# A change to a kernel

A Trainium2 kernel in Tile. Each change is traced through the code before it is run; then its result is given, and at the end why.

## The inputs

From the reference program:

~~~python
D_MODEL = 1024
BATCH = 1
SEQ = 512
DEPTH = 1
D_SC = 512
SC_KERNEL = 3
D_POOL = 512
POOL_WINDOWS = (2, 4, 8, 16)
N_POOL_GROUPS = 4
POOL_GROUP = D_POOL // N_POOL_GROUPS
POOL_OUT_GROUP = D_MODEL // N_POOL_GROUPS
D_CONF = 512
CONF_KERNEL = 31
N_DIFF_HEADS = 4
DIFF_HEAD_DIM = 64
D_DIFF_QK = N_DIFF_HEADS * 2 * DIFF_HEAD_DIM
D_DIFF_V = N_DIFF_HEADS * 2 * DIFF_HEAD_DIM
Q_BLOCK = 128
N_BRANCHES = 4
N_IN = 3 * D_SC + D_POOL + 2 * D_CONF + 2 * D_DIFF_QK + D_DIFF_V + N_BRANCHES * D_MODEL
D_FF = 2816
FFN_KERNEL = 3
EPS = 1e-6
kernel_name = "hybrid_parallel_gated_mixers"
_first_inputs = setup_inputs
_narrow_inputs = setup_inputs
~~~

The reference program's inputs, by name, type and shape:

~~~text
x: float32 [1, 512, 1024]
mix_norm: float32 [1, 1024]
w_in: float32 [1, 1024, 8704]
sc_conv: float32 [1, 3, 512]
sc_out: float32 [1, 512, 1024]
pool_w: float32 [1, 4, 128, 256]
pool_scale: float32 [1, 1024]
conf_conv: float32 [1, 31, 512]
conf_conv_b: float32 [1, 512]
conf_ln_g: float32 [1, 512]
conf_ln_b: float32 [1, 512]
conf_out: float32 [1, 512, 1024]
q_norm: float32 [1, 64]
k_norm: float32 [1, 64]
lambda_q1: float32 [1, 64]
lambda_k1: float32 [1, 64]
lambda_q2: float32 [1, 64]
lambda_k2: float32 [1, 64]
diff_subln: float32 [1, 128]
diff_out: float32 [1, 512, 1024]
w_o: float32 [1, 1024, 1024]
ffn_norm: float32 [1, 1024]
ffn_up: float32 [1, 1024, 5632]
ffn_conv: float32 [1, 3, 5632]
ffn_down: float32 [1, 2816, 1024]
~~~

## The kernel

This version passes the check below.

~~~python
import math
from contextlib import ExitStack
import concourse.bass as bass
import concourse.tile as tile
from concourse import mybir
from concourse._compat import with_exitstack
from concourse.masks import make_identity
F32 = mybir.dt.float32
F32R = mybir.dt.float32r
AF = mybir.ActivationFunctionType
ALU = mybir.AluOpType
AX = mybir.AxisListType
P = 128
T = 512
D = 1024
KD = D // P
HEADS = 4
HD = 64
DFF = 2816
NP = DFF // P
WINDOWS = (2, 4, 8, 16)
CK = 31
EPS = 1e-6
LAM_INIT = 0.8 - 0.6 * math.exp(0.0)
CW = 1024
TW = T + CK - 1
UPC = CW // P
AHEAD = 2
STEP = 14
TAP_UNITS = 330
LAG = 14
NEG = -1.0e30
COLS = {}
_n = 0
for _name, _w in (
    ("mix_norm", 8), ("ffn_norm", 8), ("sc_conv", 12), ("conf_conv", 4 * CK), ("conf_b", 4),
    ("ln_g", 4), ("ln_b", 4), ("pool_scale", 8), ("q_norm", 1), ("k_norm", 1), ("subln", 1),
    ("lam", 4 * HD), ("ffn_conv", 3 * 2 * NP),
):
    COLS[_name] = _n
    _n += _w
NCOLS = _n
@with_exitstack
def hybrid_layer_kernel(ctx: ExitStack, tc: tile.TileContext, xT: bass.AP, w: bass.AP, cols: bass.AP, out: bass.AP):
    nc = tc.nc
    const = ctx.enter_context(tc.tile_pool(name="const", bufs=1))
    big = ctx.enter_context(tc.tile_pool(name="big", bufs=1))
    wp = ctx.enter_context(tc.tile_pool(name="wp", bufs=3))
    mid = ctx.enter_context(tc.tile_pool(name="mid", bufs=44))
    tmp = ctx.enter_context(tc.tile_pool(name="tmp", bufs=10))
    sm = ctx.enter_context(tc.tile_pool(name="sm", bufs=2))
    psum = ctx.enter_context(tc.tile_pool(name="psum", bufs=8, space=bass.MemoryType.PSUM))
    def bank(name):
        return psum.tile([P, T], F32, tag="bank", name=name)
    def t2(name, dt=F32):
        return tmp.tile([P, TW], dt, tag="tmp", name=name)[:, :T]
    def m2(name, dt=F32R):
        return mid.tile([P, TW], dt, tag="mid", name=name)[:, :T]
    def padded(name, n, pool=tmp, tag="tmp"):
        t = pool.tile([P, TW], F32, tag=tag, name=name)
        nc.gpsimd.memset(t[:, :n], 0.0)
        return t
    chunks = []
    n_chunks = w.shape[0]
    def load_chunk(pieces=1):
        c = len(chunks)
        raw = wp.tile([P, CW], F32, tag="raw", name=f"wr{c}", bufs=2)
        nc.sync.dma_start(raw, w[c])
        hi = wp.tile([P, CW], F32R, tag="whi", name=f"wh{c}", bufs=3)
        lo = wp.tile([P, CW], F32R, tag="wlo", name=f"wl{c}", bufs=3)
        for i in range(pieces):
            s = slice(i * CW // pieces, (i + 1) * CW // pieces)
            nc.scalar.copy(hi[:, s], raw[:, s])
            nc.vector.tensor_tensor(out=lo[:, s], in0=raw[:, s], in1=hi[:, s].bitcast(F32), op=ALU.subtract)
        chunks.append((hi, lo))
    events = []
    state = {"unit": 0}
    def at(u, f):
        events.append((u, len(events), f))
        events.sort(key=lambda e: e[:2])
    def after(d, f):
        at(state["unit"] + d, f)
    def unit(width=1):
        u = state["unit"]
        state["unit"] += width
        while events and events[0][0] <= u:
            events.pop(0)[2]()
        c, o = divmod(u, UPC)
        while len(chunks) <= min(c + AHEAD, n_chunks - 1):
            load_chunk()
        s = slice(o * P, (o + width) * P)
        return chunks[c][0][:, s], chunks[c][1][:, s]
    def mm3(ps, a, b, start, stop):
        nc.tensor.matmul(ps, a[0], b[0], start=start, stop=False)
        nc.tensor.matmul(ps, a[0], b[1], start=False, stop=False)
        nc.tensor.matmul(ps, a[1], b[0], start=False, stop=stop)
    def project(ps, act):
        n = len(act)
        for k in range(n):
            mm3(ps, unit(), act[k], k == 0, k == n - 1)
    def project_pair(names, act):
        n = len(act)
        pss = [bank(x) for x in names]
        ws = [[] for _ in names]
        for i, ps in enumerate(pss):
            for k in range(n):
                ws[i].append(unit())
                if k < n - 1:
                    mm3(ps, ws[i][k], act[k], k == 0, False)
        for i, ps in enumerate(pss):
            mm3(ps, ws[i][n - 1], act[n - 1], n == 1, True)
        return pss
    def split(src, name, scale=None, dst=None):
        hi, lo = dst or (m2(name + "h"), m2(name + "l"))
        if scale is None:
            nc.scalar.copy(hi, src)
            nc.vector.tensor_tensor(out=lo, in0=src, in1=hi.bitcast(F32), op=ALU.subtract)
        else:
            nc.scalar.activation(hi, src, AF.Copy, scale=scale)
            nc.vector.scalar_tensor_tensor(
                out=lo, in0=src, scalar=scale, in1=hi.bitcast(F32), op0=ALU.mult, op1=ALU.subtract)
        return hi, lo
    def tsplit(src, name):
        return split(src, name, dst=(t2(name + "h", F32R), t2(name + "l", F32R)))
    colt = const.tile([P, NCOLS], F32, name="colt")
    def col(name, i=0, n=1):
        o = COLS[name] + i
        return colt[:, o:o + n]
    nc.sync.dma_start(colt[:, :16], cols[:, :16])
    xt = [m2(f"x{k}", F32) for k in range(KD)]
    raw = []
    def raw_in(k):
        nc.sync.dma_start(xt[k], xT[k])
        raw.append(split(xt[k], f"raw{k}", scale=col("mix_norm", k)))
    raw_in(0)
    load_chunk(2)
    raw_in(1)
    load_chunk(2)
    raw_in(2)
    raw_in(3)
    load_chunk(2)
    raw_in(4)
    raw_in(5)
    raw_in(6)
    raw_in(7)
    nc.sync.dma_start(colt[:, 16:], cols[:, 16:])
    ones32 = const.tile([P, P], F32, name="ones32")
    nc.gpsimd.memset(ones32, 1.0)
    ones = const.tile([P, P], F32R, name="ones")
    nc.gpsimd.tensor_copy(ones, ones32)
    epsc = const.tile([P, 1], F32, name="epsc")
    nc.gpsimd.memset(epsc, EPS)
    ident = const.tile([P, P], F32, name="ident")
    make_identity(nc, ident)
    mask = const.tile([P, T], F32, name="mask")
    nc.gpsimd.memset(mask, 0.0)
    nc.gpsimd.affine_select(
        out=mask[:, T - P:], in_=mask[:, T - P:], pattern=[[-1, P]], base=0, channel_multiplier=1,
        compare_op=ALU.is_ge, fill=NEG)
    inv = const.tile([P, 16], F32, name="inv")
    for i in range(15):
        nc.gpsimd.memset(inv[:, i:i + 1], 1.0 / (i + 1))
    half = const.tile([P, 32], F32, name="half")
    nc.gpsimd.memset(half, -0.5)
    od = [big.tile([P, HEADS, T], F32R, name=f"od{i}") for i in range(2)]
    hs = big.tile([P, KD, 2, T], F32R, name="hs")
    def rsqrt(ps, scale, dst, name):
        v = t2(name + "v")
        nc.scalar.activation(v, ps, AF.Identity, scale=scale, bias=epsc)
        s = t2(name + "s")
        nc.scalar.activation(s, v, AF.Sqrt)
        nc.vector.reciprocal(dst, s)
        nc.vector.tensor_tensor(out=s, in0=dst, in1=dst, op=ALU.mult)
        nc.vector.scalar_tensor_tensor(out=s, in0=s, scalar=-0.5, in1=v, op0=ALU.mult, op1=ALU.mult)
        nc.vector.scalar_tensor_tensor(out=dst, in0=s, scalar=1.5, in1=dst, op0=ALU.add, op1=ALU.mult)
        return dst
    def rsqrt_small(sums, scale, n, name):
        v = sm.tile([P, 32], F32, tag="rv", name=f"{name}v")
        nc.vector.tensor_scalar(out=v[:, :n], in0=sums, scalar1=scale, scalar2=EPS, op0=ALU.mult, op1=ALU.add)
        r = sm.tile([P, 32], F32, tag="rr", name=f"{name}r")
        nc.gpsimd.tensor_tensor(out=r[:, :n], in0=v[:, :n], in1=half[:, :n], op=ALU.pow)
        return r
    def colsum(total, name):
        a = tsplit(total, name)
        ps = bank(name)
        nc.tensor.matmul(ps, ones, a[0], start=True, stop=False)
        nc.tensor.matmul(ps, ones, a[1], start=False, stop=True)
        return ps
    def add_square(total, src, first, name):
        q = total if first else t2(name)
        nc.scalar.activation(q, src, AF.Square)
        if not first:
            nc.vector.tensor_tensor(out=total, in0=total, in1=q, op=ALU.add)
    rs = const.tile([P, T], F32, name="rs")
    total = const.tile([P, T], F32, name="total")
    glus = [padded(f"glu{j}", CK - 1, mid, "mid") for j in range(4)]
    def conf_glu(j, pa, pg):
        g = t2(f"g{j}")
        nc.vector.tensor_tensor(out=g, in0=pg, in1=rs, op=ALU.mult)
        nc.scalar.activation(g, g, AF.Sigmoid)
        nc.vector.tensor_tensor(out=g, in0=g, in1=rs, op=ALU.mult)
        nc.vector.tensor_tensor(out=glus[j][:, CK - 1:], in0=pa, in1=g, op=ALU.mult)
    first = [bank(f"ca{i}") for i in range(4)]
    for k in range(KD):
        for ps in first:
            mm3(ps, unit(), raw[k], k == 0, k == KD - 1)
    for k in range(KD):
        add_square(total, xt[k], k == 0, f"sq{k}")
    rsqrt(colsum(total, "ss1"), 1.0 / D, rs, "r1")
    conf_glu(0, *first[:2])
    conf_glu(1, *first[2:])
    h = []
    def norm(k):
        t = t2(f"hn{k}")
        nc.vector.scalar_tensor_tensor(
            out=t, in0=xt[k], scalar=col("mix_norm", k), in1=rs, op0=ALU.mult, op1=ALU.mult)
        h.append(split(t, f"h{k}", dst=(hs[:, k, 0, :], hs[:, k, 1, :])))
    for j in range(2, 4):
        pa, pg = bank(f"pa{j}"), bank(f"pg{j}")
        project(pa, raw)
        project(pg, raw)
        if j == 2:
            for k in range(KD):
                norm(k)
        conf_glu(j, pa, pg)
    acc31 = [None] * 4
    def tap(j, i):
        wc = col("conf_conv", j * CK + i)
        if i == 0:
            acc31[j] = m2(f"cacc{j}", F32)
            nc.vector.tensor_scalar(
                out=acc31[j], in0=glus[j][:, :T], scalar1=wc, scalar2=col("conf_b", j), op0=ALU.mult, op1=ALU.add)
        else:
            nc.vector.scalar_tensor_tensor(
                out=acc31[j], in0=glus[j][:, i:i + T], scalar=wc, in1=acc31[j], op0=ALU.mult, op1=ALU.add)
    def time_major(name):
        pss = [bank(f"{name}{t}") for t in range(4)]
        for k in range(KD):
            wk = unit(4)
            for t in range(4):
                a = (h[k][0][:, t * P:(t + 1) * P], h[k][1][:, t * P:(t + 1) * P])
                mm3(pss[t], a, wk, k == 0, k == KD - 1)
        return pss
    def grouped(a):
        return a.rearrange("p (g d) -> p g d", d=HD)
    def qk_norm(name, pss):
        sums = sm.tile([P, 4, 8], F32, tag="sums", name=f"{name}ss")
        for t in range(4):
            q = t2(f"{name}q{t}")
            nc.scalar.activation(q, pss[t], AF.Square)
            nc.vector.tensor_reduce(out=sums[:, t, :], in_=grouped(q), op=ALU.add, axis=AX.X)
        r = rsqrt_small(sums.rearrange("p t g -> p (t g)"), 1.0 / HD, 32, name)
        rows = []
        for t in range(4):
            n = m2(f"{name}n{t}", F32)
            nc.vector.tensor_tensor(
                out=grouped(n), in0=grouped(pss[t]),
                in1=r[:, t * 8:(t + 1) * 8].unsqueeze(2).broadcast_to([P, 8, HD]), op=ALU.mult)
            rows.append(n)
        return rows
    def qk_heads(name, rows, gain):
        heads = []
        for i in range(HEADS):
            pt = bank(f"{name}T{i}")
            for t in range(4):
                nc.tensor.transpose(pt[:, t * P:(t + 1) * P], rows[t][:, i * P:(i + 1) * P], ident)
            heads.append(split(pt, f"{name}h{i}", scale=gain))
        return heads
    qg = const.tile([P, 1], F32, name="qg")
    nc.vector.tensor_scalar(out=qg, in0=col("q_norm"), scalar1=HD ** -0.5, scalar2=None, op0=ALU.mult)
    og = const.tile([P, 1], F32, name="og")
    nc.vector.tensor_scalar(out=og, in0=col("subln"), scalar1=1.0 - LAM_INIT, scalar2=None, op0=ALU.mult)
    lamt = t2("lamt")[:, :2 * HD].rearrange("p (a d) -> p a d", d=HD)
    lv = col("lam", 0, 4 * HD).rearrange("p (a d) -> p a d", d=HD)
    for i in range(2):
        nc.vector.tensor_tensor(out=lamt[:, i, :], in0=lv[:, 2 * i, :], in1=lv[:, 2 * i + 1, :], op=ALU.mult)
    lam2 = sm.tile([P, 2], F32, tag="lam2", name="lam2")
    nc.vector.tensor_reduce(out=lam2, in_=lamt, op=ALU.add, axis=AX.X)
    lam = const.tile([P, 1], F32, name="lamc")
    qrows = qk_norm("q", time_major("q"))
    kps = time_major("k")
    qT = qk_heads("q", qrows, qg)
    krows = qk_norm("k", kps)
    vps = time_major("v")
    kT = []
    after(2, lambda: kT.extend(qk_heads("k", krows, col("k_norm"))))
    v = [split(vps[t], f"v{t}") for t in range(4)]
    nc.scalar.activation(lam2, lam2, AF.Exp)
    nc.vector.tensor_tensor(out=lam, in0=lam2[:, 0:1], in1=lam2[:, 1:2], op=ALU.subtract)
    nc.vector.tensor_scalar(out=lam, in0=lam, scalar1=LAM_INIT, scalar2=None, op0=ALU.add)
    po = [None] * 4
    def scores(i, hd):
        n = (i + 1) * P
        qs = slice(i * P, n)
        sc = [bank(f"sc{i}{hd}{m}") for m in range(2)]
        for a, b, s0, s1 in ((0, 0, True, False), (0, 1, False, False), (1, 0, False, True)):
            for m in range(2):
                r = slice(m * HD, (m + 1) * HD)
                nc.tensor.matmul(sc[m][:, :n], qT[hd][a][r, qs], kT[hd][b][r, :n], start=s0, stop=s1)
        st = sm.tile([P, 4], F32, tag="st", name=f"st{i}{hd}")
        ps = []
        for m in range(2):
            p = t2(f"p{i}{hd}{m}")
            nc.vector.tensor_tensor_reduce(
                out=p[:, :n], in0=sc[m][:, :n], in1=mask[:, T - n:], scale=-1.0, scalar=-NEG, op0=ALU.add, op1=ALU.min,
                accum_out=st[:, m:m + 1])
            nc.scalar.activation(
                p[:, :n], p[:, :n], AF.Exp, bias=st[:, m:m + 1], scale=-1.0, accum_out=st[:, 2 + m:3 + m])
            ps.append(p)
        nc.vector.reciprocal(st[:, 2:4], st[:, 2:4])
        nc.vector.tensor_tensor(out=st[:, 3:4], in0=st[:, 3:4], in1=lam, op=ALU.mult)
        nc.scalar.activation(ps[1][:, :n], ps[1][:, :n], AF.Copy, scale=st[:, 3:4])
        nc.vector.scalar_tensor_tensor(
            out=ps[0][:, :n], in0=ps[0][:, :n], scalar=st[:, 2:3], in1=ps[1][:, :n],
            op0=ALU.mult, op1=ALU.subtract)
        after(LAG, lambda: values(i, hd, ps[0]))
    def values(i, hd, a):
        n = (i + 1) * P
        pt = bank(f"aT{i}{hd}")
        for j in range(i + 1):
            js = slice(j * P, (j + 1) * P)
            nc.tensor.transpose(pt[:, js], a[:, js], ident)
        at_ = tuple(x[:, :n] for x in (t2(f"ah{i}{hd}", F32R), t2(f"al{i}{hd}", F32R)))
        split(pt[:, :n], "", dst=at_)
        after(4, lambda: weighted(i, hd, at_))
    def weighted(i, hd, at_):
        if hd == 0:
            po[i] = bank(f"o{i}")
        vs = slice(hd * P, (hd + 1) * P)
        for j in range(i + 1):
            js = slice(j * P, (j + 1) * P)
            mm3(po[i][:, vs], (at_[0][:, js], at_[1][:, js]), (v[j][0][:, vs], v[j][1][:, vs]), j == 0, j == i)
        if hd == HEADS - 1:
            q = t2(f"oq{i}")
            nc.scalar.activation(q, po[i], AF.Square)
            so = sm.tile([P, HEADS], F32, tag="so", name=f"so{i}")
            nc.vector.tensor_reduce(out=so, in_=q.rearrange("p (g d) -> p g d", d=P), op=ALU.add, axis=AX.X)
            r = rsqrt_small(so, 1.0 / P, HEADS, f"or{i}")
            nc.vector.tensor_tensor(
                out=q.rearrange("p (g d) -> p g d", d=P), in0=po[i].rearrange("p (g d) -> p g d", d=P),
                in1=r[:, :HEADS].unsqueeze(2).broadcast_to([P, HEADS, P]), op=ALU.mult)
            after(LAG, lambda: turn(i, q))
    def turn(i, o):
        pt = bank(f"oT{i}")
        for hd in range(HEADS):
            hs_ = slice(hd * P, (hd + 1) * P)
            nc.tensor.transpose(pt[:, hs_], o[:, hs_], ident)
        ts = slice(i * P, (i + 1) * P)
        split(pt.rearrange("p (g d) -> p g d", d=P), "", scale=og, dst=(od[0][:, :, ts], od[1][:, :, ts]))
    u0 = state["unit"] + 8
    for i in range(4):
        for hd in range(HEADS):
            at(u0 + STEP * (i * HEADS + hd), lambda i=i, hd=hd: scores(i, hd))
    taps = [(j, i) for j in range(4) for i in range(CK)]
    u1, u2 = state["unit"], state["unit"] + TAP_UNITS
    for n, (j, i) in enumerate(taps):
        at(u1 + (u2 - u1) * n // len(taps), lambda j=j, i=i: tap(j, i))
    ysc = []
    def sc_in(j):
        pc = bank(f"c{j}")
        project(pc, h)
        c = t2(f"cs{j}")
        nc.scalar.copy(c, pc)
        px = bank(f"x{j}")
        project(px, h)
        u = padded(f"u{j}", 2)
        nc.vector.tensor_tensor(out=u[:, 2:2 + T], in0=px, in1=c, op=ALU.mult)
        nc.scalar.activation(c, u[:, 2:2 + T], AF.Copy, scale=col("sc_conv", j * 3 + 2))
        for i in (1, 0):
            nc.vector.scalar_tensor_tensor(
                out=c, in0=u[:, i:i + T], scalar=col("sc_conv", j * 3 + i), in1=c, op0=ALU.mult, op1=ALU.add)
        pb = bank(f"b{j}")
        project(pb, h)
        nc.vector.tensor_tensor(out=c, in0=pb, in1=c, op=ALU.mult)
        ysc.append(split(c, f"ysc{j}"))
    ypool = []
    def pool_in(g):
        win = WINDOWS[g]
        pp = bank(f"pi{g}")
        project(pp, h)
        x = padded(f"px{g}", 16)
        nc.scalar.copy(x[:, 16:16 + T], pp)
        cur, w2 = x, 1
        while w2 < win:
            nxt = tmp.tile([P, TW], F32, tag="tmp", name=f"ps{g}_{w2}")
            lo = 2 * w2 - 1
            nc.gpsimd.tensor_tensor(
                out=nxt[:, lo:16 + T], in0=cur[:, lo:16 + T], in1=cur[:, lo - w2:16 + T - w2], op=ALU.add)
            cur, w2 = nxt, 2 * w2
        o = t2(f"po{g}")
        nc.vector.scalar_tensor_tensor(
            out=o, in0=cur[:, 16:16 + T], scalar=1.0 / win, in1=x[:, 16:16 + T], op0=ALU.mult, op1=ALU.subtract)
        n = win - 1
        e = sm.tile([P, 16], F32, tag="edge", name=f"pe{g}")
        nc.vector.tensor_tensor(out=e[:, :n], in0=cur[:, 16:16 + n], in1=inv[:, :n], op=ALU.mult)
        nc.vector.tensor_tensor(out=o[:, :n], in0=e[:, :n], in1=x[:, 16:16 + n], op=ALU.subtract)
        ypool.append(split(o, f"yp{g}"))
    for j in range(4):
        sc_in(j)
    for g in range(4):
        pool_in(g)
    acc = [None] * KD
    merged = []
    def gate(m, name, keep=False):
        pg = bank(f"gt{name}{m}")
        project(pg, h)
        g = m2(f"sg{name}{m}", F32) if keep else t2(f"sg{name}{m}")
        nc.scalar.activation(g, pg, AF.Sigmoid)
        return g
    def merge(m, py, g, scale=None, first=False, last=False):
        o = m2(f"acc{m}", F32) if first else g
        if scale is None:
            nc.vector.tensor_tensor(out=o, in0=py, in1=g, op=ALU.mult)
        else:
            nc.vector.scalar_tensor_tensor(out=o, in0=py, scalar=scale, in1=g, op0=ALU.mult, op1=ALU.mult)
        if first:
            acc[m] = o
        else:
            nc.vector.tensor_tensor(out=acc[m], in0=acc[m], in1=o, op=ALU.add)
        if last:
            merged.append(split(acc[m], f"mg{m}"))
    def mixed(m, name, act):
        py = bank(f"y{name}{m}")
        project(py, act)
        return py
    for m in range(KD):
        py = mixed(m, "s", ysc)
        merge(m, py, gate(m, "s"), first=True)
    for m in range(KD):
        py = mixed(m, "p", [ypool[m // 2]])
        merge(m, py, gate(m, "p"), scale=col("pool_scale", m))
    ydiff = [(od[0][:, i, :], od[1][:, i, :]) for i in range(HEADS)]
    for m in range(KD):
        py = mixed(m, "d", ydiff)
        merge(m, py, gate(m, "d"))
    yconf = []
    gates = []
    def norm_mean():
        t = t2("cm")
        nc.vector.tensor_tensor(out=t, in0=acc31[0], in1=acc31[1], op=ALU.add)
        for j in (2, 3):
            nc.vector.tensor_tensor(out=t, in0=t, in1=acc31[j], op=ALU.add)
        mu = colsum(t, "mu")
        for j in range(4):
            nc.vector.scalar_tensor_tensor(
                out=acc31[j], in0=mu, scalar=-1.0 / 512, in1=acc31[j], op0=ALU.mult, op1=ALU.add)
            add_square(total, acc31[j], j == 0, f"cv{j}")
    def norm_out():
        rl = rsqrt(colsum(total, "var"), 1.0 / 512, t2("rl"), "rl")
        for j in range(4):
            a = acc31[j]
            nc.vector.tensor_tensor(out=a, in0=a, in1=rl, op=ALU.mult)
            nc.scalar.activation(a, a, AF.Silu, scale=col("ln_g", j), bias=col("ln_b", j))
            yconf.append(split(a, f"yc{j}"))
    for m in range(KD):
        if m == 2:
            while events:
                events.pop(0)[2]()
            norm_mean()
        if m == 4:
            norm_out()
        gates.append(gate(m, "c", True))
    for m in range(KD):
        merge(m, mixed(m, "c", yconf), gates[m], last=True)
    x1 = []
    for m in range(KD):
        x1.append(m2(f"x1{m}", F32))
        nc.sync.dma_start(x1[m], xT[m])
    x2 = []
    def wo_out(m, ps):
        nc.vector.tensor_tensor(out=x1[m], in0=ps, in1=x1[m], op=ALU.add)
        x2.append(split(x1[m], f"x2{m}", scale=col("ffn_norm", m), dst=(hs[:, m, 0, :], hs[:, m, 1, :])))
        add_square(total, x1[m], m == 0, f"sr{m}")
    pss = project_pair(["wo0", "wo1"], merged)
    for m in range(2):
        wo_out(m, pss[m])
    for m in range(2, KD):
        ps = bank(f"wo{m}")
        project(ps, merged)
        wo_out(m, ps)
    acts = []
    def ffn_conv(ps, p, half):
        u = padded(f"f{p}{half}", 2)
        nc.vector.tensor_tensor(out=u[:, 2:2 + T], in0=ps, in1=rs, op=ALU.mult)
        c = t2(f"fc{p}{half}")
        o = (half * NP + p) * 3
        nc.scalar.activation(c, u[:, 2:2 + T], AF.Copy, scale=col("ffn_conv", o + 2))
        for i in (1, 0):
            nc.vector.scalar_tensor_tensor(
                out=c, in0=u[:, i:i + T], scalar=col("ffn_conv", o + i), in1=c, op0=ALU.mult, op1=ALU.add)
        return c
    for p in range(NP):
        if p == 0:
            pss = project_pair(["fg0", "fu0"], x2)
            rsqrt(colsum(total, "ss2"), 1.0 / D, rs, "r2")
        else:
            pss = [bank(f"fg{p}"), bank(f"fu{p}")]
            for ps in pss:
                project(ps, x2)
        g = ffn_conv(pss[0], p, 0)
        nc.scalar.activation(g, g, AF.Silu)
        u = ffn_conv(pss[1], p, 1)
        nc.vector.tensor_tensor(out=g, in0=g, in1=u, op=ALU.mult)
        dst = (od[0][:, p, :], od[1][:, p, :]) if p < HEADS else None
        acts.append(split(g, f"a{p}", dst=dst))
    for m in range(KD):
        ps = bank(f"dn{m}")
        project(ps, acts)
        o = t2(f"out{m}")
        nc.vector.tensor_tensor(out=o, in0=ps, in1=x1[m], op=ALU.add)
        nc.sync.dma_start(out[m], o)
def _layout(x, mix_norm, w_in, sc_conv, sc_out, pool_w, pool_scale, conf_conv, conf_conv_b, conf_ln_g, conf_ln_b,
            conf_out, q_norm, k_norm, lambda_q1, lambda_k1, lambda_q2, lambda_k2, diff_subln, diff_out, w_o,
            ffn_norm, ffn_up, ffn_conv, ffn_down):
    import numpy as np
    f = np.float32
    xT = np.ascontiguousarray(np.asarray(x, f)[0].T.reshape(KD, P, T))
    def blocks(a):
        a = np.asarray(a, f)
        return a.reshape(a.shape[0] // P, P, a.shape[1] // P, P)
    w_in = np.asarray(w_in, f)[0]
    win = blocks(w_in)
    so, co, do, wo = (blocks(np.asarray(a, f)[0]) for a in (sc_out, conf_out, diff_out, w_o))
    up, dn = blocks(np.asarray(ffn_up, f)[0]), blocks(np.asarray(ffn_down, f)[0])
    pw = np.asarray(pool_w, f)[0]
    parts = []
    def tile_of(b, m):
        parts.extend(b[k, :, m, :] for k in range(b.shape[0]))
    for k in range(KD):
        parts.extend(win[k, :, m, :] for m in (16, 20, 17, 21))
    for j in range(2, 4):
        tile_of(win, 16 + j)
        tile_of(win, 20 + j)
    for c0 in (3072, 3584, 4096):
        parts.extend(w_in[k * P:(k + 1) * P, c0:c0 + 512] for k in range(KD))
    for j in range(4):
        for base in (4, 8, 0):
            tile_of(win, base + j)
    for g in range(4):
        tile_of(win, 12 + g)
    for br, outs in ((0, so), (1, None), (3, do), (2, None)):
        for m in range(KD):
            if br == 2:
                tile_of(win, 36 + br * 8 + m)
                continue
            if outs is None:
                parts.append(pw[m // 2][:, (m % 2) * P:(m % 2 + 1) * P])
            else:
                tile_of(outs, m)
            tile_of(win, 36 + br * 8 + m)
    for m in range(KD):
        tile_of(co, m)
    for m in range(KD):
        tile_of(wo, m)
    for p in range(NP):
        tile_of(up, p)
        tile_of(up, NP + p)
    for m in range(KD):
        tile_of(dn, m)
    stream = np.concatenate(parts, axis=1)
    w = np.ascontiguousarray(stream.reshape(P, -1, CW).transpose(1, 0, 2))
    def chan(v):
        v = np.asarray(v, f)
        return v.reshape(-1, P).T
    def taps(c):
        c = np.asarray(c, f)[0]
        return c.reshape(c.shape[0], -1, P).transpose(2, 1, 0).reshape(P, -1)
    def twice(v):
        v = np.asarray(v, f)[0]
        return np.concatenate([v, v])[:, None]
    lam = np.concatenate([np.asarray(a, f)[0] for a in (lambda_q1, lambda_k1, lambda_q2, lambda_k2)])
    cols = np.concatenate([
        chan(mix_norm), chan(ffn_norm), taps(sc_conv), taps(conf_conv), chan(conf_conv_b), chan(conf_ln_g),
        chan(conf_ln_b), chan(pool_scale), twice(q_norm), twice(k_norm), chan(diff_subln),
        np.broadcast_to(lam, (P, lam.size)), taps(ffn_conv)], axis=1)
    return {"xT": xT, "w": w, "cols": np.ascontiguousarray(cols)}
def kernel(**inputs):
    import numpy as np
    import concourse.bacc as bacc
    from concourse.bass_utils import run_bass_kernel_spmd
    arrays = _layout(**inputs)
    nc = bacc.Bacc("TRN2", target_bir_lowering=False, num_devices=1)
    args = [
        nc.dram_tensor(n, a.shape, mybir.dt.from_np(a.dtype), kind="ExternalInput").ap() for n, a in arrays.items()]
    args.append(nc.dram_tensor("outT", (KD, P, T), F32, kind="ExternalOutput").ap())
    with tile.TileContext(nc) as tc:
        hybrid_layer_kernel(tc, *args)
    r = run_bass_kernel_spmd(nc, [arrays], core_ids=[0])
    o = np.asarray(r.results[0]["outT"])
    return np.ascontiguousarray(o.reshape(D, T).T)[None]
~~~

## The check

Each version is built for the chip and then run in the instruction-level simulator with its race detector on. The run must end, and the outputs must be finite and agree with the reference within bounds. A version can fail by a data race, a semaphore race, a deadlock, NaN or inf, wrong values, a read of memory that it has not written, or a refusal by the build. The simulator fills memory that was never written with NaN and refuses most reads of bytes that still belong to an earlier tile. Tile gives a tile its slot at its first write; tiles of one tag take their slots in the order in which the code first writes them, while other ready work may be reordered; a deadlock over slots is found when the kernel is built. The race detector takes semaphore waits and drains, with what follows from them, as order. Queue order serves between TensorE's matmuls and transposes, except in the row-tile case below; on another engine it does not order a compute instruction's write after an earlier compute instruction's read, whatever the distance. It also counts as data races, when nothing orders them, two engines on one PSUM bank and 32-partition quadrant, reads included; two matmuls from different row tiles of one tiling mode into one bank and quadrant; and two Pool instructions in which different Q7 cores both read or both write the same 16 partitions, the cores being counted from each operand's start partition. A wait on an engine's compute instruction covers its earlier compute instructions. Most reads of SBUF or PSUM bytes last written under another tensor's name are refused, padding included.

## Change 1, to the kernel above

~~~diff
--- before.py
+++ after.py
@@ -27,7 +27,17 @@
 UPC = CW // P
 AHEAD = 2
 STEP = 14
-TAP_UNITS = 330
+TAP0 = 32
+TAP1 = 500
+VLAG = 6
+OLAG = 8
+WARM = 8
+NLAG = 6
+ALAG = 8
+HP = 50
+RLAG = 4
+QLAG = 20
+MANUAL = []
 LAG = 14
 NEG = -1.0e30
 COLS = {}
@@ -40,15 +50,16 @@
     COLS[_name] = _n
     _n += _w
 NCOLS = _n
+NG = 16
 @with_exitstack
 def hybrid_layer_kernel(ctx: ExitStack, tc: tile.TileContext, xT: bass.AP, w: bass.AP, cols: bass.AP, out: bass.AP):
     nc = tc.nc
     const = ctx.enter_context(tc.tile_pool(name="const", bufs=1))
     big = ctx.enter_context(tc.tile_pool(name="big", bufs=1))
     wp = ctx.enter_context(tc.tile_pool(name="wp", bufs=3))
-    mid = ctx.enter_context(tc.tile_pool(name="mid", bufs=44))
+    mid = ctx.enter_context(tc.tile_pool(name="mid", bufs=36))
     tmp = ctx.enter_context(tc.tile_pool(name="tmp", bufs=10))
-    sm = ctx.enter_context(tc.tile_pool(name="sm", bufs=2))
+    sm = ctx.enter_context(tc.tile_pool(name="sm", bufs=4))
     psum = ctx.enter_context(tc.tile_pool(name="psum", bufs=8, space=bass.MemoryType.PSUM))
     def bank(name):
         return psum.tile([P, T], F32, tag="bank", name=name)
@@ -62,16 +73,23 @@
         return t
     chunks = []
     n_chunks = w.shape[0]
+    early = []
+    def fetch(c, pieces=1):
+        raw = wp.tile([P, CW], F32, tag="raw", name=f"wr{c}", bufs=2)
+        for i in range(pieces):
+            s = slice(i * CW // pieces, (i + 1) * CW // pieces)
+            nc.sync.dma_start(raw[:, s], w[c][:, s])
+        return raw
     def load_chunk(pieces=1):
         c = len(chunks)
-        raw = wp.tile([P, CW], F32, tag="raw", name=f"wr{c}", bufs=2)
-        nc.sync.dma_start(raw, w[c])
+        raw = early.pop(0) if early else fetch(c)
         hi = wp.tile([P, CW], F32R, tag="whi", name=f"wh{c}", bufs=3)
         lo = wp.tile([P, CW], F32R, tag="wlo", name=f"wl{c}", bufs=3)
-        for i in range(pieces):
-            s = slice(i * CW // pieces, (i + 1) * CW // pieces)
-            nc.scalar.copy(hi[:, s], raw[:, s])
-            nc.vector.tensor_tensor(out=lo[:, s], in0=raw[:, s], in1=hi[:, s].bitcast(F32), op=ALU.subtract)
+        with tc.high_priority(HP):
+            for i in range(pieces):
+                s = slice(i * CW // pieces, (i + 1) * CW // pieces)
+                nc.scalar.copy(hi[:, s], raw[:, s])
+                nc.vector.tensor_tensor(out=lo[:, s], in0=raw[:, s], in1=hi[:, s].bitcast(F32), op=ALU.subtract)
         chunks.append((hi, lo))
     events = []
     state = {"unit": 0}
@@ -122,32 +140,50 @@
         return hi, lo
     def tsplit(src, name):
         return split(src, name, dst=(t2(name + "h", F32R), t2(name + "l", F32R)))
-    colt = const.tile([P, NCOLS], F32, name="colt")
+    gains = const.tile([P, NG], F32, name="gains")
+    colt = const.tile([P, NCOLS - NG], F32, name="colt")
     def col(name, i=0, n=1):
         o = COLS[name] + i
-        return colt[:, o:o + n]
-    nc.sync.dma_start(colt[:, :16], cols[:, :16])
-    xt = [m2(f"x{k}", F32) for k in range(KD)]
-    raw = []
-    def raw_in(k):
-        nc.sync.dma_start(xt[k], xT[k])
-        raw.append(split(xt[k], f"raw{k}", scale=col("mix_norm", k)))
-    raw_in(0)
-    load_chunk(2)
-    raw_in(1)
-    load_chunk(2)
-    raw_in(2)
-    raw_in(3)
-    load_chunk(2)
-    raw_in(4)
-    raw_in(5)
-    raw_in(6)
-    raw_in(7)
-    nc.sync.dma_start(colt[:, 16:], cols[:, 16:])
+        return gains[:, o:o + n] if o < NG else colt[:, o - NG:o - NG + n]
     ones32 = const.tile([P, P], F32, name="ones32")
     nc.gpsimd.memset(ones32, 1.0)
     ones = const.tile([P, P], F32R, name="ones")
-    nc.gpsimd.tensor_copy(ones, ones32)
+    nc.scalar.copy(ones, ones32)
+    od = [big.tile([P, HEADS, T], F32R, name=f"od{i}") for i in range(2)]
+    hs = big.tile([P, KD, 2, T], F32R, name="hs")
+    at_ = [big.tile([P, 4, T], F32R, name=f"at{i}") for i in range(2)]
+    xt = [od[k // 4][:, k % 4, :].bitcast(F32) for k in range(KD)]
+    raw = []
+    total = const.tile([P, T], F32, name="total")
+    def raw_in(k):
+        raw.append(split(xt[k], f"raw{k}", scale=col("mix_norm", k)))
+    nc.sync.dma_start(gains, cols[:, :NG])
+    nc.sync.dma_start(xt[0], xT[0])
+    early.append(fetch(0, 2))
+    nc.sync.dma_start(xt[1], xT[1])
+    early.append(fetch(1))
+    nc.sync.dma_start(od[0][:, 2:4, :].bitcast(F32), xT[2:4].rearrange("k p t -> p k t"))
+    nc.sync.dma_start(od[1].bitcast(F32), xT[4:8].rearrange("k p t -> p k t"))
+    zeros = t2("zeros", F32R)
+    nc.vector.memset(zeros.bitcast(F32), 0.0)
+    warm = psum.tile([P, T], F32, tag="bank", name="warm")
+    for i in range(WARM):
+        nc.tensor.matmul(warm, zeros[:, :P], zeros, start=True, stop=True)
+    def add_square(total, src, first, name, eng=None):
+        q = total if first else t2(name)
+        nc.scalar.activation(q, src, AF.Square)
+        if not first:
+            (eng or nc.vector).tensor_tensor(out=total, in0=total, in1=q, op=ALU.add)
+    with tc.manual_schedule(engines={mybir.EngineType.Activation, mybir.EngineType.DVE}):
+        raw_in(0)
+        load_chunk(2)
+        raw_in(1)
+        load_chunk(2)
+        for k in range(2):
+            add_square(total, xt[k], k == 0, f"sq{k}", nc.gpsimd)
+    nc.sync.dma_start(colt, cols[:, NG:])
+    if MANUAL:
+        ctx.enter_context(tc.manual_schedule(engines={getattr(mybir.EngineType, e) for e in MANUAL}))
     epsc = const.tile([P, 1], F32, name="epsc")
     nc.gpsimd.memset(epsc, EPS)
     ident = const.tile([P, P], F32, name="ident")
@@ -162,14 +198,12 @@
         nc.gpsimd.memset(inv[:, i:i + 1], 1.0 / (i + 1))
     half = const.tile([P, 32], F32, name="half")
     nc.gpsimd.memset(half, -0.5)
-    od = [big.tile([P, HEADS, T], F32R, name=f"od{i}") for i in range(2)]
-    hs = big.tile([P, KD, 2, T], F32R, name="hs")
     def rsqrt(ps, scale, dst, name):
         v = t2(name + "v")
         nc.scalar.activation(v, ps, AF.Identity, scale=scale, bias=epsc)
         s = t2(name + "s")
-        nc.scalar.activation(s, v, AF.Sqrt)
-        nc.vector.reciprocal(dst, s)
+        nc.scalar.activation(s, v, AF.Ln)
+        nc.scalar.activation(dst, s, AF.Exp, scale=-0.5)
         nc.vector.tensor_tensor(out=s, in0=dst, in1=dst, op=ALU.mult)
         nc.vector.scalar_tensor_tensor(out=s, in0=s, scalar=-0.5, in1=v, op0=ALU.mult, op1=ALU.mult)
         nc.vector.scalar_tensor_tensor(out=dst, in0=s, scalar=1.5, in1=dst, op0=ALU.add, op1=ALU.mult)
@@ -186,13 +220,9 @@
         nc.tensor.matmul(ps, ones, a[0], start=True, stop=False)
         nc.tensor.matmul(ps, ones, a[1], start=False, stop=True)
         return ps
-    def add_square(total, src, first, name):
-        q = total if first else t2(name)
-        nc.scalar.activation(q, src, AF.Square)
-        if not first:
-            nc.vector.tensor_tensor(out=total, in0=total, in1=q, op=ALU.add)
     rs = const.tile([P, T], F32, name="rs")
-    total = const.tile([P, T], F32, name="total")
+    rsT = const.tile([P, 4], F32, name="rsT")
+    rs2T = const.tile([P, 4], F32, name="rs2T")
     glus = [padded(f"glu{j}", CK - 1, mid, "mid") for j in range(4)]
     def conf_glu(j, pa, pg):
         g = t2(f"g{j}")
@@ -201,14 +231,30 @@
         nc.vector.tensor_tensor(out=g, in0=g, in1=rs, op=ALU.mult)
         nc.vector.tensor_tensor(out=glus[j][:, CK - 1:], in0=pa, in1=g, op=ALU.mult)
     first = [bank(f"ca{i}") for i in range(4)]
+    def input_norm():
+        ps = bank("ss1")
+        for t in range(4):
+            nc.tensor.matmul(ps[:, t:t + 1], total[:, t * P:(t + 1) * P], ones32[:, :1], start=True, stop=True)
+        r = rsqrt_small(ps[:, :4], 1.0 / D, 4, "r1")
+        nc.vector.tensor_copy(rsT, r[:, :4])
+        nc.vector.scalar_tensor_tensor(
+            out=rs2T, in0=rsT, scalar=1.0 / HD, in1=rsT, op0=ALU.mult, op1=ALU.mult)
+        after(RLAG, spread_norm)
+    def spread_norm():
+        pb = bank("rsb")
+        for t in range(4):
+            nc.tensor.matmul(
+                pb[:, t * P:(t + 1) * P], rsT[:, t:t + 1].broadcast_to([P, P]), ident, start=True, stop=True)
+        nc.scalar.copy(rs, pb)
+        conf_glu(0, *first[:2])
+        conf_glu(1, *first[2:])
     for k in range(KD):
+        if k >= 2:
+            raw_in(k)
+            add_square(total, xt[k], k == 0, f"sq{k}", nc.gpsimd)
         for ps in first:
             mm3(ps, unit(), raw[k], k == 0, k == KD - 1)
-    for k in range(KD):
-        add_square(total, xt[k], k == 0, f"sq{k}")
-    rsqrt(colsum(total, "ss1"), 1.0 / D, rs, "r1")
-    conf_glu(0, *first[:2])
-    conf_glu(1, *first[2:])
+    input_norm()
     h = []
     def norm(k):
         t = t2(f"hn{k}")
@@ -219,10 +265,9 @@
         pa, pg = bank(f"pa{j}"), bank(f"pg{j}")
         project(pa, raw)
         project(pg, raw)
-        if j == 2:
-            for k in range(KD):
-                norm(k)
         conf_glu(j, pa, pg)
+    for k in range(KD):
+        after(NLAG * k, lambda k=k: norm(k))
     acc31 = [None] * 4
     def tap(j, i):
         wc = col("conf_conv", j * CK + i)
@@ -238,25 +283,30 @@
         for k in range(KD):
             wk = unit(4)
             for t in range(4):
-                a = (h[k][0][:, t * P:(t + 1) * P], h[k][1][:, t * P:(t + 1) * P])
+                a = (raw[k][0][:, t * P:(t + 1) * P], raw[k][1][:, t * P:(t + 1) * P])
                 mm3(pss[t], a, wk, k == 0, k == KD - 1)
         return pss
     def grouped(a):
         return a.rearrange("p (g d) -> p g d", d=HD)
     def qk_norm(name, pss):
-        sums = sm.tile([P, 4, 8], F32, tag="sums", name=f"{name}ss")
+        rows = []
         for t in range(4):
             q = t2(f"{name}q{t}")
             nc.scalar.activation(q, pss[t], AF.Square)
-            nc.vector.tensor_reduce(out=sums[:, t, :], in_=grouped(q), op=ALU.add, axis=AX.X)
-        r = rsqrt_small(sums.rearrange("p t g -> p (t g)"), 1.0 / HD, 32, name)
-        rows = []
+            sums = sm.tile([P, 8], F32, tag="sums", name=f"{name}ss{t}")
+            nc.vector.tensor_reduce(out=sums, in_=grouped(q), op=ALU.add, axis=AX.X)
+            nc.vector.tensor_scalar(
+                out=sums, in0=sums, scalar1=rs2T[:, t:t + 1], scalar2=EPS, op0=ALU.mult, op1=ALU.add)
+            nc.gpsimd.tensor_tensor(out=sums, in0=sums, in1=half[:, :8], op=ALU.pow)
+            rows.append(sums)
+        def apply(t):
+            n = m2(f"{name}n{t}", F32)
+            nc.vector.scalar_tensor_tensor(
+                out=grouped(n), in0=grouped(pss[t]), scalar=rsT[:, t:t + 1],
+                in1=rows[t].unsqueeze(2).broadcast_to([P, 8, HD]), op0=ALU.mult, op1=ALU.mult)
+            rows[t] = n
         for t in range(4):
-            n = m2(f"{name}n{t}", F32)
-            nc.vector.tensor_tensor(
-                out=grouped(n), in0=grouped(pss[t]),
-                in1=r[:, t * 8:(t + 1) * 8].unsqueeze(2).broadcast_to([P, 8, HD]), op=ALU.mult)
-            rows.append(n)
+            after(ALAG + 2 * t, lambda t=t: apply(t))
         return rows
     def qk_heads(name, rows, gain):
         heads = []
@@ -277,18 +327,20 @@
     lam2 = sm.tile([P, 2], F32, tag="lam2", name="lam2")
     nc.vector.tensor_reduce(out=lam2, in_=lamt, op=ALU.add, axis=AX.X)
     lam = const.tile([P, 1], F32, name="lamc")
+    taps = [(j, i) for j in range(4) for i in range(CK)]
+    u1, u2 = state["unit"] + TAP0, state["unit"] + TAP1
+    for n, (j, i) in enumerate(taps):
+        at(u1 + (u2 - u1) * n // len(taps), lambda j=j, i=i: tap(j, i))
     qrows = qk_norm("q", time_major("q"))
-    kps = time_major("k")
-    qT = qk_heads("q", qrows, qg)
-    krows = qk_norm("k", kps)
+    qT, kT = [], []
+    after(QLAG, lambda: qT.extend(qk_heads("q", qrows, qg)))
+    krows = qk_norm("k", time_major("k"))
+    after(QLAG, lambda: kT.extend(qk_heads("k", krows, col("k_norm"))))
     vps = time_major("v")
-    kT = []
-    after(2, lambda: kT.extend(qk_heads("k", krows, col("k_norm"))))
-    v = [split(vps[t], f"v{t}") for t in range(4)]
+    v = [split(vps[t], f"v{t}", scale=rsT[:, t:t + 1]) for t in range(4)]
     nc.scalar.activation(lam2, lam2, AF.Exp)
     nc.vector.tensor_tensor(out=lam, in0=lam2[:, 0:1], in1=lam2[:, 1:2], op=ALU.subtract)
     nc.vector.tensor_scalar(out=lam, in0=lam, scalar1=LAM_INIT, scalar2=None, op0=ALU.add)
-    po = [None] * 4
     def scores(i, hd):
         n = (i + 1) * P
         qs = slice(i * P, n)
@@ -320,41 +372,30 @@
         for j in range(i + 1):
             js = slice(j * P, (j + 1) * P)
             nc.tensor.transpose(pt[:, js], a[:, js], ident)
-        at_ = tuple(x[:, :n] for x in (t2(f"ah{i}{hd}", F32R), t2(f"al{i}{hd}", F32R)))
-        split(pt[:, :n], "", dst=at_)
-        after(4, lambda: weighted(i, hd, at_))
-    def weighted(i, hd, at_):
-        if hd == 0:
-            po[i] = bank(f"o{i}")
+        split(pt[:, :n].rearrange("p (j q) -> p j q", q=P), "",
+              dst=tuple(x[:, :i + 1, i * P:n] for x in at_))
+        if i == 3:
+            after(VLAG, lambda: weighted(hd))
+    def weighted(hd):
+        po = bank(f"o{hd}")
         vs = slice(hd * P, (hd + 1) * P)
-        for j in range(i + 1):
-            js = slice(j * P, (j + 1) * P)
-            mm3(po[i][:, vs], (at_[0][:, js], at_[1][:, js]), (v[j][0][:, vs], v[j][1][:, vs]), j == 0, j == i)
-        if hd == HEADS - 1:
-            q = t2(f"oq{i}")
-            nc.scalar.activation(q, po[i], AF.Square)
-            so = sm.tile([P, HEADS], F32, tag="so", name=f"so{i}")
-            nc.vector.tensor_reduce(out=so, in_=q.rearrange("p (g d) -> p g d", d=P), op=ALU.add, axis=AX.X)
-            r = rsqrt_small(so, 1.0 / P, HEADS, f"or{i}")
-            nc.vector.tensor_tensor(
-                out=q.rearrange("p (g d) -> p g d", d=P), in0=po[i].rearrange("p (g d) -> p g d", d=P),
-                in1=r[:, :HEADS].unsqueeze(2).broadcast_to([P, HEADS, P]), op=ALU.mult)
-            after(LAG, lambda: turn(i, q))
-    def turn(i, o):
-        pt = bank(f"oT{i}")
-        for hd in range(HEADS):
-            hs_ = slice(hd * P, (hd + 1) * P)
-            nc.tensor.transpose(pt[:, hs_], o[:, hs_], ident)
-        ts = slice(i * P, (i + 1) * P)
-        split(pt.rearrange("p (g d) -> p g d", d=P), "", scale=og, dst=(od[0][:, :, ts], od[1][:, :, ts]))
+        for j in range(4):
+            q = slice(j * P, T)
+            mm3(po[:, q], (v[j][0][:, vs], v[j][1][:, vs]), (at_[0][:, j, q], at_[1][:, j, q]), j == 0, j == 3)
+        q = t2(f"oq{hd}")
+        nc.scalar.activation(q, po, AF.Square)
+        a = tsplit(q, f"oq{hd}")
+        after(OLAG, lambda: head_out(hd, po, a))
+    def head_out(hd, po, a):
+        ps = bank(f"os{hd}")
+        nc.tensor.matmul(ps, ones, a[0], start=True, stop=False)
+        nc.tensor.matmul(ps, ones, a[1], start=False, stop=True)
+        r = rsqrt(ps, 1.0 / P, t2(f"or{hd}"), f"or{hd}")
+        nc.vector.scalar_tensor_tensor(out=r, in0=po, scalar=og, in1=r, op0=ALU.mult, op1=ALU.mult)
+        split(r, "", dst=(od[0][:, hd, :], od[1][:, hd, :]))
     u0 = state["unit"] + 8
-    for i in range(4):
-        for hd in range(HEADS):
-            at(u0 + STEP * (i * HEADS + hd), lambda i=i, hd=hd: scores(i, hd))
-    taps = [(j, i) for j in range(4) for i in range(CK)]
-    u1, u2 = state["unit"], state["unit"] + TAP_UNITS
-    for n, (j, i) in enumerate(taps):
-        at(u1 + (u2 - u1) * n // len(taps), lambda j=j, i=i: tap(j, i))
+    for n in range(16):
+        at(u0 + STEP * n, lambda n=n: scores(n % 4, n // 4))
     ysc = []
     def sc_in(j):
         pc = bank(f"c{j}")
~~~

### Trace

1. The diff, hunk by hunk.
 - Constants: `TAP_UNITS` is replaced by TAP0/TAP1 and several lags; `NG = 16`.
 - Pools: `mid` goes from 44 to 36 slots, `sm` from 2 to 4.
 - `fetch`/`early` take over the raw chunk DMA; the hi/lo split sits in `high_priority`.
 - `colt` splits into `gains` (16 columns) and the rest.
 - `ones` is copied on ScalarE.
 - `od` and `hs` move up, a new `at_` is added, and `xt` becomes F32 views of `od`.
 - Eight warm-up matmuls use `zeros` and a bank `warm`.
 - `add_square` gains an engine argument.
 - `rsqrt` uses Ln and Exp.
 - `input_norm`/`spread_norm` replace the colsum of `total`; `rsT` and `rs2T` are new.
 - `norm` runs as events, and `time_major` reads `raw`.
 - `qk_norm` works per tile, with deferred `apply`.
 - Scores run head by head; `weighted` produces the transposed output; `head_out` replaces `turn`.

2. SBUF space. A mid slot is 542*4 = 2168 bytes, 2176 if padded to 32. Eight fewer save 17408 bytes. `at_` adds 2*4*512*4 = 16384. The sm tags go from about 2*544 = 1088 to 4*416 = 1664 bytes, adding 576. `gains` is taken out of `colt`, and `rsT`, `rs2T` add about 64. The net is about -384 bytes, so space closes.

3. Chunks. `early` holds wr0 and wr1, both raw slots. Two `load_chunk(2)` calls pop them; the first `unit()` has len(chunks)=2 <= 2 and fetches chunk 2. The order holds, and both hi/lo halves are written before use.

4. Are `xt` bytes in `od` overwritten before their last read? The last reader is `norm(7)`. Units reach 64 after the conf projections, so norms fall at 64..106. The first `head_out` for head 0 comes after scores n=3 at 210, values 224, weighted 230, head_out 238. Each access goes through the same `od` tiles, so Tile orders the reuse. It closes.

5. New operands. `total[:, t*P:(t+1)*P]` against `ones32[:, :1]` gives one fp32 column per t; each start clears bits over the bank, but the four columns never accumulate, and the Trainium skill's PSUM page says that only bits are cleared, not data. The rsT broadcast against `ident` gives rs along time on every partition. Pool reads `total`, `q`, `v`, `half` and `sums`, all SBUF. `zeros` is written by memset through an F32 view and read as F32R; no printed line refuses that, and zero needs no rounding.

6. Arithmetic. Raw q is rs times short of h@W, so the mean square needs rs²/HD: `rs2T` supplies it, EPS follows, the power is -0.5, and `apply` multiplies by `rsT`. v is scaled by `rsT[:, t:t+1]`. These agree with the reference form.

7. `at_` and `po`. `values(i)` writes rows 0..i, column block i; `weighted` reads row j, columns j*128..511, that is blocks i >= j, all written by the four values calls of that head. The j=0 start covers all 512 columns, so later j add onto set bits. Head 0's values end at 224, weighted is at 230, and head 1's first values come at 238. It closes.

8. PSUM in the q/k/v phase. q holds 4 banks and k takes 4 at unit 96. q's apply events run at 104..110, emitted by unit 112, so the four banks are free for the transposes at 116. The same happens for k at 136..144 against kT at 148 and v's four. It closes at 8.

9. Mid slots, early part: raw 16, glu 4, cacc0, q rows 4, qT 8 = 33 at unit 116. At 148, v's loop has passed raw[0..4], freeing 10; q rows are freed; with k rows and kT the count is 16-10+4+1+8+4+8 = 31. With v at 160: 4+1+8+8+8 = 29.

10. Middle part. Scores of head hd end at 210, 266, 322, 378, freeing 4 slots each. At 288 the demand is heads 2,3: 8, v 8, glu 3, cacc 2, ysc 8, ypool 8 = 37, one more than 36. Does that lock? The 37th tile is the lo of yp3; its slot comes from scores n=11 at 322, which needs only tmp, psum and sm. Until then py0, py1, py2, pg2 and two score banks make 6. Other ready work passes, so this is a stall.

11. The same again at 336: head 3's 4, v 8, glu 2, cacc 3, ysc 8, ypool 8, acc0..2 = 36, so acc3 waits for scores n=15 at 378. Then py3..py6, py7, pg7 and two score banks are exactly 8, and tmp holds four gates, one pending p and two new p, 7 of 10. It can proceed.

12. End of the mixers: acc 8, gates 8, yconf 8 = 24; cacc's 4 are consumed in `norm_out`, traced before the last four gates. Each final merge adds a pair and frees a gate and an acc, so this closes. Later merged 16 and x1 8 make 24.

13. FFN, untouched by the diff but drawing on the shrunken pool. `x1.append(m2(f"x1{m}", F32))` holds 8 mid slots, read last by `in1=x1[m]` in the down loop. In the FFN loop, `dst = (od[0][:, p, :], od[1][:, p, :]) if p < HEADS else None` puts p=0..3 into `od`; `acts.append(split(g, f"a{p}", dst=dst))` takes two mid slots for each p=4..21. NP = 2816/128 = 22, so 18*2 = 36. Together 8+36 = 44, exactly the old `bufs=44`. The pool now has 36.

14. Can slots come back in time? After x1, 28 remain: p=4..17 fill them. p=18's hi tile needs a slot. Merged, yconf, acc and gates are already released and counted as free. An acts slot is freed only after `project(ps, acts)` for m=7, since every dn m reads all 22 pairs. An x1 slot is freed only after the add of its m, which needs a complete dn bank, including k=18..21. dn0 therefore waits for a18, which waits for a slot held by x1 or a4..a17, which wait for dn. Unlike steps 10 and 11, no other ready work breaks the cycle.

15. Weighing. The warm-up operand of step 5 is only a possible objection. The stalls of steps 10 and 11 resolve. The cycle of step 14 is certain on every schedule, because 44 tiles must be live at once in 36 slots. The forecast is a slot deadlock found when the kernel is built.

Verdict before the run: it deadlocks (chance of passing: 3 in 100).

### Result

The version deadlocked.

~~~text
DeadlockException: Deadlock detected!
Tile a18h_5856 (needed by I-5858, InstTensorCopy from kernel.py::134) is waiting for a slot of tag 'mid' of pool 'mid' (bufs=36); all of that tag's slots are held by a10h_5200, a10l_5201, a11h_5282, a11l_5283, a12h_5364, a12l_5365, a13h_5446, a13l_5447, a14h_5528, a14l_5529, a15h_5610, a15l_5611, a16h_5692, a16l_5693, a17h_5774, a17l_5775, a4h_4708, a4l_4709, a5h_4790, a5l_4791, a6h_4872, a6l_4873, a7h_4954, a7l_4955, a8h_5036, a8l_5037, a9h_5118, a9l_5119, x10_3985, x11_3987, x12_3989, x13_3991, x14_3993, x15_3995, x16_3997, x17_3999.
Tile wh141_6297 (needed by I-6299, InstTensorCopy from kernel.py::91) is waiting for a slot of tag 'whi' of pool 'wp' (bufs=3); all of that tag's slots are held by wh135_6109, wh138_6203, wh140_6263.
Tile wr143_6355 (needed by I-6356, InstDMACopy from kernel.py::81) is waiting for a slot of tag 'raw' of pool 'wp' (bufs=2); all of that tag's slots are held by wr141_6295, wr142_6325.
If the tiles on a line above must be live at the same time, raise bufs= for their tag or give some of them another tag.
  line 627, in kernel: with tile.TileContext(nc) as tc:
~~~

## Trying a fix

Steps 13 and 14 found it: a18h lacks one of 36 mid slots, held by x10 to x17 and fourteen pairs, a4 to a17. wh141 and wr143 wait downstream. Eight tiles must leave mid; idle `at_` holds four pairs, keeping `bufs=36`.

~~~diff
--- before.py
+++ after.py
@@ -543,5 +543,6 @@
         u = ffn_conv(pss[1], p, 1)
         nc.vector.tensor_tensor(out=g, in0=g, in1=u, op=ALU.mult)
-        dst = (od[0][:, p, :], od[1][:, p, :]) if p < HEADS else None
+        keep = od if p < HEADS else at_
+        dst = (keep[0][:, p % HEADS, :], keep[1][:, p % HEADS, :]) if p < 2 * HEADS else None
         acts.append(split(g, f"a{p}", dst=dst))
     for m in range(KD):
~~~

Pairs a4 to a7 go to `at_`, whose last attention reads precede the FFN, and Tile orders that reuse. Mid then holds 8 x1 tiles and 14 pairs: 8+28 = 36, with nothing further drawn from the tag. No SBUF is added. The count has no spare slot, but every holder can finish. A hidden fault remains possible, chiefly `zeros`, written through an F32 view and read as F32R, or a race; the closed count weighs more. Chance of passing: 83 in 100.

The patched version was refused by the build.

~~~text
DOES NOT COMPILE: [INTERNAL_ERROR] [NCC_INLA001] Unhandled exception with message: === BIR verification failed ===
Reason: Instruction output is consumed by FP32r matmult I-3051 but is not rounded to FP32r
Instruction: I-89
Opcode: DMACopy
Instruction Source: (DMACopy: I-89)Source Kernel "kernel:"File "kernel.py",line 161
Output index: 0
Argument AP:
Access Pattern: [[2048,128],[1,512]]
Offset: 0
Memory Location: {od0_82}@SB<0,26848>(128x8192)#Internal DebugInfo: <od0_82||[128, 4, 512]>
[cut]
~~~

### A second try, on top of the first

The first fault is gone: no slot deadlock is reported, and one that it hid now shows. The build refuses I-89, a DMACopy into `od0` at offset 0, 512 elements per partition: `nc.sync.dma_start(xt[0], xT[0])`. The change made `xt` F32 views of `od`, so unrounded F32 lands in a location that an FP32r matmult, I-3051, consumes, likely one over `ydiff`. The later overwrite by `head_out` does not lift the refusal. The two grouped DMAs into `od` share the slip, and so does `zeros`, memset through an F32 view and read by the F32R warm-up. The message is cut. A repair must give `xt` F32 tiles of its own and round `zeros` by a copy. Tag mid serves without raising `bufs` or adding SBUF.

~~~diff
--- before.py
+++ after.py
@@ -153,5 +153,5 @@
     hs = big.tile([P, KD, 2, T], F32R, name="hs")
     at_ = [big.tile([P, 4, T], F32R, name=f"at{i}") for i in range(2)]
-    xt = [od[k // 4][:, k % 4, :].bitcast(F32) for k in range(KD)]
+    xt = [m2(f"x{k}", F32) for k in range(KD)]
     raw = []
     total = const.tile([P, T], F32, name="total")
@@ -163,8 +163,10 @@
     nc.sync.dma_start(xt[1], xT[1])
     early.append(fetch(1))
-    nc.sync.dma_start(od[0][:, 2:4, :].bitcast(F32), xT[2:4].rearrange("k p t -> p k t"))
-    nc.sync.dma_start(od[1].bitcast(F32), xT[4:8].rearrange("k p t -> p k t"))
+    for k in range(2, KD):
+        nc.sync.dma_start(xt[k], xT[k])
+    zeros32 = t2("zeros32")
+    nc.vector.memset(zeros32, 0.0)
     zeros = t2("zeros", F32R)
-    nc.vector.memset(zeros.bitcast(F32), 0.0)
+    nc.scalar.copy(zeros, zeros32)
     warm = psum.tile([P, T], F32, tag="bank", name="warm")
     for i in range(WARM):
~~~

F32 DMAs now reach only F32 tiles, and ScalarE writes `zeros` as F32R, like `ones`. Before the qT heads, mid needs at most 8 xt, 16 raw, 4 glu, one cacc and 4 q rows: 33 of 36. norm(7) at unit 106 releases the last xt before qT at 116, so later counts stand. One more tmp tile lives briefly. Another refusal behind the cut message, or a race not yet reached, is the remaining risk. Chance of passing: 80 in 100.

The patched version passed the check.

The run confirms both patches together; the patched version was not run on a chip. For the check they cure both faults. The slip claimed by "so does `zeros`" is not shown: the refusal names a DMACopy into `od0`, so "must" is not borne out there, and that hunk was not tested alone. Given up are the inputs' place in `od` and the two grouped DMAs, now six.

## Why change 1 failed

Tiles of one tag that must be live at once may not outnumber its `bufs`: this follows from the code and the first message. Before the change, `bufs=44` met the FFN's demand exactly.

The second rule is the build's: what a DMA brings from the kernel's inputs into a tile that an FP32r matmult consumes has to be written rounded. The refusal seems to have gone by memory location, since `head_out` rewrites those bytes before a matmult reads them. Earlier, `xt` had F32 tiles in `mid`, and `od` had only F32R writers.

On a chip. The build stops while the instructions are being ordered, so no program exists and nothing reaches a chip.

The trace in hindsight. Steps 13 and 14 decided the first fault, and their counts hold.

Step 4 closes on the reuse of the `od` bytes. The order of accesses holds, but the step leaves out the element type: an F32 DMA into an F32R tile is what the build refused in the second run.

Step 11 is false on where the slot for `acc3` comes from. `ysc[0]` is read last by the projection into py7 at unit 372, so its two slots come back before scores n=15 at 378; that the stall resolves still holds.

Steps 4 and 7 give event units that are slightly too early. `unit` raises `state["unit"]` before it runs the events, so each `after` called from an event lands one unit later: for head 0 the last values fall at 225, weighted at 232 and head_out at 241, and head 1's first values fall at 239. The order that those steps rely on is unchanged.

The first message shows that ordering got past the mixers, which settles the stalls asked about in steps 10 and 11 for that version. The operand doubt of step 5 is not settled by the runs printed here: neither message names `zeros`, and the patched version writes it by a copy instead.

To carry over. When a change lowers `bufs` for a tag, recount that tag's live tiles in every later phase, including code the diff leaves alone, and check whether the consumer that frees a slot needs a tile still waiting for one. When it moves data into another tile, check the element type that the tile's matmuls read as well as the order of reuse.
